# A change to a kernel

A Trainium2 kernel in raw Bass. Each change is traced through the code before it is run; then its result is given, and at the end why.

## The inputs

From the reference program:

~~~python
D_MODEL = 1024
BATCH = 1
SEQ = 1024
DEPTH = 1
CHUNK = 64
D_MIX = D_MODEL
ATTN_WIDTH = D_MIX // 2
HGRN_WIDTH = D_MIX - ATTN_WIDTH
ATTN_HEAD_DIM = 64
ATTN_HEADS = ATTN_WIDTH // ATTN_HEAD_DIM
HGRN_HEAD_DIM = 128
HGRN_HEADS = HGRN_WIDTH // HGRN_HEAD_DIM
LEFT_CHUNKS = 8
BAND = (LEFT_CHUNKS + 1) * CHUNK
REL_CLIP = 128
N_REL = 2 * REL_CLIP + 1
D_FF = 2816
RMS_EPS = 1e-6
PROJ_SIZES = (ATTN_WIDTH, ATTN_WIDTH, ATTN_WIDTH, HGRN_WIDTH, HGRN_WIDTH, HGRN_WIDTH, HGRN_WIDTH)
PROJ_COLS = sum(PROJ_SIZES)
PROJ_SPLITS = tuple(int(v) for v in np.cumsum(PROJ_SIZES)[:-1])
kernel_name = "hybrid_chunk_attn_hgrn2_macaron"
_drawn_inputs = setup_inputs
def setup_inputs(seed: int = 0) -> dict:
    key = jax.random.key(seed)
    ks = jax.random.split(key, 20)
    f32 = jnp.float32
    def w(k, shape, fan_in):
        return jax.random.normal(k, shape, f32) * (fan_in ** -0.5)
    def gain(k, shape):
        return 1.0 + 0.05 * jax.random.normal(k, shape, f32)
    return {
        "x": jax.random.normal(ks[0], (BATCH, SEQ, D_MODEL), f32),
        "ffn1_norm_g": gain(ks[1], (DEPTH, D_MODEL)),
        "ffn1_w_gate": w(ks[2], (DEPTH, D_MODEL, D_FF), D_MODEL),
        "ffn1_w_up": w(ks[3], (DEPTH, D_MODEL, D_FF), D_MODEL),
        "ffn1_w_down": w(ks[4], (DEPTH, D_FF, D_MODEL), D_FF),
        "mix_norm_g": gain(ks[5], (DEPTH, D_MODEL)),
        "w_in": w(ks[6], (DEPTH, D_MODEL, PROJ_COLS), D_MODEL),
        "attn_q_norm_g": gain(ks[7], (DEPTH, ATTN_HEAD_DIM)),
        "attn_k_norm_g": gain(ks[8], (DEPTH, ATTN_HEAD_DIM)),
        "attn_rel_bias": 0.1 * jax.random.normal(ks[9], (DEPTH, ATTN_HEADS, N_REL), f32),
        "hgrn_lower_bounds": 0.1 * jax.random.normal(ks[10], (DEPTH + 1, HGRN_WIDTH), f32),
        "hgrn_out_norm_g": gain(ks[11], (DEPTH, HGRN_HEAD_DIM)),
        "w_out": w(ks[12], (DEPTH, D_MIX, D_MODEL), D_MIX),
        "ffn2_norm_g": gain(ks[13], (DEPTH, D_MODEL)),
        "ffn2_w_gate": w(ks[14], (DEPTH, D_MODEL, D_FF), D_MODEL),
        "ffn2_w_up": w(ks[15], (DEPTH, D_MODEL, D_FF), D_MODEL),
        "ffn2_w_down": w(ks[16], (DEPTH, D_FF, D_MODEL), D_FF),
    }
def setup_inputs(seed=0):
    import zlib
    import numpy as np
    out = dict(_drawn_inputs(seed))
    spreads = {}
    factors = {'attn_q_norm_g': 8.0,
     'attn_k_norm_g': 8.0,
     'attn_rel_bias': 8.0,
     'hgrn_lower_bounds': 8.0,
     'hgrn_out_norm_g': 2.704,
     'ffn2_norm_g': 2.968}
    for name, (base, spread) in spreads.items():
        noise = np.random.default_rng([zlib.crc32(name.encode()), seed]).standard_normal(out[name].shape)
        drawn = base * np.exp(spread * noise) if base else spread * noise
        out[name] = __import__('jax').numpy.asarray(drawn.astype(out[name].dtype))
    for name, factor in factors.items():
        out[name] = (out[name] * factor).astype(out[name].dtype)
    return out
~~~

## The kernel

This version passes the check below. Parts that the changes do not touch are left out, as marked.

~~~python
from contextlib import ExitStack
import numpy as np
import concourse.bass as bass
from concourse import mybir
F32 = mybir.dt.float32
F32R = mybir.dt.float32r
U8 = mybir.dt.uint8
ALU = mybir.AluOpType
ACT = mybir.ActivationFunctionType
AX_X = mybir.AxisListType.X
P = 128
T = 1024
D = 1024
TT = T // P
KT = D // P
HALF = 512
# ... lines 17 to 19 left out
AH = 8
DH = 64
PROJ_OUTS = 8 * 7
HH = 4
CHUNK = 64
KEY_TILES = 5
BAND = KEY_TILES * P
# ... lines 27 to 30 left out
MASKED = -1.0e30
# ... lines 32 to 81 left out
UNITS = [[(7, 5, 0)], [(6, 5, 0)], [(5, 5, 0)], [(4, 5, 0)],
         [(3, 4, 0), (0, 1, 4 * P)], [(2, 3, 0), (1, 2, 3 * P)]]
NU = 2 * len(UNITS)
PAIRS = AH // 2
NV = NU * PAIRS
# ... lines 87 to 89 left out
OUT_STEPS = NU // 2
STEPS = NV // 2
CAT_ORDER = (4, 5, 6, 7, 0, 1, 2, 3)
def out_step(p, g):
    return OUT_STEPS * (p + 1) + (0 if g == 0 else 1 if p == PAIRS - 1 else 2)
def unit(v):
    return v // NU, v % 2, UNITS[(v % NU) // 2]
# ... lines 97 to 113 left out
def build(nc, x, ffn1_norm_g, ffn1_w_gate, ffn1_w_up, ffn1_w_down, mix_norm_g, w_in, attn_q_norm_g,
# ... lines 115 to 117 left out
    with ExitStack() as ctx:
        feat = nc.dram_tensor("feat_scratch", [2 * HH * P, T], F32, kind="Internal").ap()
        tok = nc.dram_tensor("tok_scratch", [T, 5, HALF], F32, kind="Internal").ap()
        ro_d = nc.dram_tensor("ro_scratch", [T, HALF], F32, kind="Internal").ap()
        bias_d = nc.dram_tensor("bias_scratch", [AH, P, BAND], F32, kind="Internal").ap()
        ext_d = nc.dram_tensor("ext_scratch", [AH, EXT], F32, kind="Internal").ap()
        hid_d = nc.dram_tensor("hid_scratch", [NPROD, NPAIR, P, HALF], F32, kind="Internal").ap()
        wd_d = nc.dram_tensor("wd_scratch", [4, NPAIR, P, HALF], F32, kind="Internal").ap()
        x_d = nc.dram_tensor("x_scratch", [T, D], F32, kind="Internal").ap()
        def keep(name, shape, dt=F32, where=ctx, side="left"):
            return where.enter_context(nc.sbuf_tensor(name, shape, dt, side=side))
        def sem(name):
            return ctx.enter_context(nc.semaphore(name))
        ident = keep("ident", [P, P])
        ss = keep("ss", [P, 3 * TT])
        rstd = keep("rstd", [P, 3 * TT])
        mhalf = keep("mhalf", [P, 16])
        lbs = keep("lbs", [P, 2, HH])
        lb = keep("lb", [P, 3, HH])
        gn = keep("gn", [P, P])
        qkg = keep("qkg", [P, 2])
        ssq = keep("ssq", [P, 2, 16])
        rsq = keep("rsq", [P, 2, 16])
        raw = keep("raw", [P, RING, 1024])
        whi = keep("whi", [P, RING, 1024], F32R)
# ... lines 143 to 158 left out
        with ExitStack() as c:
            hThi = keep("hThi", [P, KT, T], F32R, c)
            hTlo = keep("hTlo", [P, KT, T], F32R, c)
# ... lines 162 to 170 left out
        with ExitStack() as c:
            vin = keep("v_in", [P, 2, TT, P], where=c)
            qT = keep("qT", [P, 2, T], where=c)
            kT = keep("kT", [P, 2, T], where=c)
            bias = keep("bias", [P, 2, 2, BAND], where=c)
            S = keep("S", [P, SLOTS, BAND], where=c)
            Pr = keep("Pr", [P, SLOTS, BAND], where=c)
            PT = keep("PT", [P, SLOTS, BAND], where=c)
            used = 4 * (4 * T + 2 * TT * P + 4 * BAND + 3 * SLOTS * BAND)
            keep("clear_of_hT_and_y", [P, (4 * 2 * KT * T + 4 * 2 * D - used) // 4], where=c)
# ... lines 181 to 183 left out
            outT = keep("outT", [P, 2, T], where=c)
        with ExitStack() as c:
            fF = keep("fF", [P, T], where=c, side="right")
            fQ = keep("fQ", [P, T], where=c, side="right")
            hK = keep("hK", [P, T], where=c, side="right")
            hQ = keep("hQ", [P, T], where=c, side="right")
            hV = keep("hV", [P, TT, P], where=c, side="right")
            hG = keep("hG", [P, TT, P], where=c, side="right")
            tot = keep("tot", [P, T], where=c, side="right")
            aT = keep("aT", [P, T], where=c, side="right")
            kS = keep("kS", [P, TT, P], where=c, side="right")
            st = keep("st", [P, TT, P], where=c, side="right")
            mk = keep("mk", [P, (LEVELS - 1) * HALF], U8, c, "right")
            sso = keep("sso", [P, TT], where=c, side="right")
            rso = keep("rso", [P, TT], where=c, side="right")
        with ExitStack() as c:
# ... lines 200 to 205 stand in the diff
            return y[:, t % 2, :] if R == R_MIX else xs[:, t, :]
        def weight(buf, w, F):
            at = (w + 2 * F) % PLACES
            return buf[:, at // 2, at % 2 * HALF:(at % 2 + 1) * HALF]
        def raw_weight(w):
            e, i = WEIGHTS[w]
# ... lines 212 to 224 left out
        ps = ctx.enter_context(nc.psum_tensor("ps", [P, 8 * HALF], F32))
        def bank(b, n=HALF):
            return ps[:, b * HALF:b * HALF + n]
# ... lines 228 to 241 left out
        y_ready = sem("y_ready")
        turned = sem("turned")
# ... lines 244 to 279 left out
        proj_done = sem("proj_done")
        proj_evac = sem("proj_evac")
        proj_stored = [sem(f"proj_stored{s}") for s in range(2)]
# ... lines 283 to 308 left out
        rel_loaded = sem("rel_loaded")
        ext_step = sem("ext_step")
        ext_stored = sem("ext_stored")
        bias_stored = sem("bias_stored")
        qk_gain_loaded = sem("qk_gain_loaded")
# ... lines 314 to 321 stand in the diff
        qk_rstd = sem("qk_rstd")
        qk_normed = sem("qk_normed")
        qk_turned = sem("qk_turned")
        qkT_ready = sem("qkT_ready")
        unit_scores = sem("unit_scores")
# ... lines 327 to 331 left out
        unit_out = sem("unit_out")
# ... lines 333 to 337 left out
        pool_passed = sem("pool_passed")
        block = ctx.enter_context(nc.Block())
        def wait_PT(eng, v):
            if by_scalar(v):
                eng.wait_ge(PT_by_scalar, (v + 1) // 3)
# ... lines 343 to 349 stand in the diff
        def _(sp):
            def piece(m, adv, src, shape):
                if m >= RING:
                    sp.wait_ge(split_lo, m - RING + 1 + adv)
                else:
                    sp.wait_ge(piece_ready, NPIECE - 3 + m if m < 3 else NPIECE - 4)
# ... lines 356 to 358 left out
                sp.dma_start(dst, src).then_inc(raw_loaded[slot(m)], 16)
            def gate_up(F, e, w_gate, w_up):
                if e >= 2:
                    sp.wait_ge(w_ready, NW * F + (weight_no(e - 2, S4) if e > 2 else weight_no(0, 3)) + 1)
                elif F:
                    sp.wait_ge(split_lo, P_OUT + PIECES_OUT)
# ... lines 365 to 367 left out
                for r, w in enumerate((wg, wu)):
                    dst = raw[:, 2 * (e % 2) + r, :].rearrange("p (k c) -> p k c", k=KT)
                    sp.dma_start(dst, w[:, :, f * P:(f + 1) * P]).then_inc(gu_loaded[e % 2], 16)
            def load_down(F, k, w_down):
                if k:
                    sp.wait_ge(wd_stored, 64 * (NPAIR * F + k))
                else:
                    sp.wait_ge(t34_ready, 4 * F + 4)
                for half in range(2):
                    f = k + NPAIR * half
                    dst = wdb[:, 2 * half:2 * half + 2, :].rearrange("p a c -> p (a c)")
                    sp.dma_start(dst, w_down[0][f * P:(f + 1) * P, :]).then_inc(wd_loaded, 16)
            def store_down_sums(F, k):
                sp.wait_ge(wd_sums, 4 * (NPAIR * F + k) + 4)
                for a in range(4):
                    sp.dma_start(wd_d[a, k], wdb[:, a, :]).then_inc(wd_stored, 16)
            def store_hid(F, e, i):
                sp.wait_ge(hid_ready, 2 * FT * F + 2 * e + (2 if i == A22 else 1))
                sp.dma_start(hid_d[i, e // 2], hid[:, e % 2, 1 if i == A22 else 0, :])\
                  .then_inc(hid_stored[i], 16)
            def store_hid_sum(F, k, i):
                at = {S3: 1, S1: 2, S2: 3, S4: 4}[i]
                sp.wait_ge(hid_sums, 4 * (NPAIR * F + k) + at)
                src = {S3: hidS[:, :], S1: hid[:, 0, 1, :], S2: hid[:, 0, 0, :], S4: hid[:, 1, 0, :]}[i]
                sp.dma_start(hid_d[i, k], src).then_inc(hid_stored[i], 16)
            def down_piece(F, n, w_down):
                i, k = n // NPAIR, n % NPAIR
                if n >= RAW_RING:
                    sp.wait_ge(piece_ready, NPIECE * F + n - RAW_RING + 1)
                elif n < 2:
                    sp.wait_ge(w_ready, NW * F + weight_no(FT - 2, S4) + 1)
                elif n < 4:
                    sp.wait_ge(w_ready, NW * (F + 1))
                else:
                    sp.wait_ge(prod_done, SEQ * (F + 1))
                if k == 0:
                    sp.wait_ge(hid_stored[i], 16 * NPAIR * (F + 1))
                    if i == 1:
                        sp.wait_ge(wd_stored, 64 * NPAIR * (F + 1))
                dst = raw_piece(n)
                here = piece_loaded[n % RAW_RING]
                sp.dma_start(dst[:, 0:HALF], hid_d[i, k]).then_inc(here, 16)
# ... lines 410 to 414 left out
                sp.dma_start(dst[:, HALF:D], src).then_inc(here, 16)
            def ffn(F, w_gate, w_up, w_down, x_src):
# ... lines 417 to 438 left out
                for n in range(8, NPIECE):
                    down_piece(F, n, w_down)
                    if n >= 12 and n % 2 == 0 and (n - 12) // 2 < TT:
                        t = (n - 12) // 2
                        if t == 0:
                            for i in range(NPROD):
                                sp.wait_ge(hid_stored[i], 16 * NPAIR * (F + 1))
                        sp.dma_start(xs[:, t, :], x_src[t * P:(t + 1) * P, :]).then_inc(x_loaded[t], 16)
                    if F and n == 46:
                        for tt in range(4):
                            sp.wait_ge(taken, EVACS + 8 + tt + 1)
                            sp.dma_start(out[0, tt * P:(tt + 1) * P, 0:HALF], xs[:, tt, 0:HALF])\
                              .then_inc(out_stored, 16)
            for t in range(4):
                sp.dma_start(xs[:, t, :], x[0, t * P:(t + 1) * P, :]).then_inc(x_loaded[t], 16)
            gate_up(0, 0, ffn1_w_gate, ffn1_w_up)
            for t in range(4, TT):
                sp.dma_start(xs[:, t, :], x[0, t * P:(t + 1) * P, :]).then_inc(x_loaded[t], 16)
# ... lines 457 to 460 left out
                for q in range(4):
                    piece(n0 + q, adv, wi[q][:, :, ds(col, HALF)], 2)
            mix_group(3 * HALF, P_MIX, 0)
            with sp.Fori(0, 3) as n:
                mix_group(HALF * n + 4 * HALF, P_MIX + 4, 4 * n)
# ... lines 466 to 474 stand in the diff
                sp.wait_ge(x_added, TT + t + 1)
                sp.dma_start(x_d[t * P:(t + 1) * P, :], xs[:, t, :]).then_inc(x_saved[t], 16)
            ffn(1, ffn2_w_gate, ffn2_w_up, ffn2_w_down, x_d)
            for t in range(4, TT):
                sp.wait_ge(taken, EVACS + 20 + t - 4 + 1)
                sp.dma_start(out[0, t * P:(t + 1) * P, :], xs[:, t, :]).then_inc(out_stored, 16)
            for t in range(4):
                sp.wait_ge(taken, EVACS + 24 + t + 1)
                sp.dma_start(out[0, t * P:(t + 1) * P, HALF:D], xs[:, t, HALF:D]).then_inc(out_stored, 16)
            sp.wait_ge(out_stored, 16 * 12)
        @block.tensor
        def _(pe):
# ... lines 487 to 491 left out
            def turn_tile(R, t):
                r = TT * R + t
                if R == R_CAT:
                    if t == 0:
                        pe.wait_ge(head_out, 2 * PAIRS - 1)
# ... lines 497 to 501 left out
                else:
                    pe.wait_ge(y_ready, TT * norm_no(R) + t + 1)
# ... lines 504 to 519 left out
                for k in range(KT):
                    mm = pe.transpose(ps[:, c0 + k * P:c0 + (k + 1) * P],
                                      src[:, k * P:(k + 1) * P], ident[:, :])
                mm.then_inc(turned, 1)
# ... lines 524 to 601 left out
            def group(n0, advn, feature, hook):
                base = P_MIX + 4 * n0
                for o in range(8):
                    idx = 8 * n0 + o
                    if idx >= 4:
                        pe.wait_ge(proj_evac, idx - 3 + 8 * advn)
# ... lines 608 to 626 left out
                    mm.then_inc(proj_done, 1)
                    hook(2 * o + 1)
            def hgrn(j):
                def hook(at):
                    if at in LEVEL_AT:
                        L = LEVEL_AT[at]
                        pe.wait_ge(scaled, 9 * j + L + 1)
                        if L == 0:
                            pe.wait_ge(ro_ready, j + 1)
                            for c in range(TT):
                                mm = pe.matmul(ps[:, c * P:(c + 1) * P], hK[:, c * P:(c + 1) * P],
                                               fQ[:, c * P:(c + 1) * P], start=True, stop=True)
                        else:
# ... lines 640 to 644 left out
                            for c in range(TT):
                                mm = pe.matmul(
                                    ps[:, b * HALF + c * 64:b * HALF + (c + 1) * 64],
                                    hK[:, c * P:(c + 1) * P], q[:, c, :, 1, :], start=True, stop=True)
                        mm.then_inc(scores_done, 1)
                    elif at == TURN_AT:
                        pe.wait_ge(scaled, 9 * j + 9)
                        for c in range(TT):
                            mm = pe.transpose(ps[:, c * P:(c + 1) * P], hK[:, c * P:(c + 1) * P], ident[:, :])
                        mm.then_inc(k_turned, 1)
                    elif at == OUTER_AT:
# ... lines 656 to 658 left out
                        for c in range(TT - 1):
                            mm = pe.matmul(ps[:, 2 * HALF + c * P:2 * HALF + (c + 1) * P],
                                           kS[:, c, :], hV[:, c, :], start=True, stop=True)
                        mm.then_inc(outer_done, 1)
                    elif at == READ_AT:
                        pe.wait_ge(state_step, 7 * j + 7)
                        for c in range(TT):
                            dst = ps[:, c * P:(c + 1) * P]
# ... lines 667 to 683 left out
            with pe.Fori(0, HH - 1) as j:
                group(3, j, False, hgrn(j))
            def turn_qk(p, w, b):
                pe.wait_ge(qk_normed, 2 * p + w + 1)
                for t in range(TT):
                    mm = pe.transpose(ps[:, b * HALF + t * P:b * HALF + (t + 1) * P],
                                      (qin, kin)[w][:, t, :], ident[:, :])
                mm.then_inc(qk_turned, 2)
            last_head = hgrn(HH - 1)
            def last_hook(at):
                last_head(at)
                if at == OUTER_AT:
                    pe.wait_ge(proj_evac, 54)
                    turn_qk(0, 0, 4)
                if at == READ_AT:
                    turn_qk(0, 1, 2)
            group(3 + HH - 1, 0, False, last_hook)
            def scores(w):
                p, _, parts = unit(2 * w)
# ... lines 703 to 708 stand in the diff
                last = [None, None]
                for t, n, c0 in parts:
                    lo = (t - n + 1) * P
                    for c, m in ((c0, min(n * P, HALF - c0)), (HALF, c0 + n * P - HALF)):
# ... lines 713 to 719 stand in the diff
                last[0].then_inc(unit_scores, 1)
                last[1].then_inc(unit_scores, 1)
            def turn(v):
                pe.wait_ge(unit_exp, v + 1)
                if v:
                    wait_PT(pe, v - 1)
                else:
                    pe.wait_ge(qkT_ready, 2)
                for c in range(KEY_TILES):
                    mm = pe.transpose(ps[:, 4 * HALF + c * P:4 * HALF + (c + 1) * P],
                                      Pr[:, v % SLOTS, c * P:(c + 1) * P], ident[:, :])
                mm.then_inc(unit_turned, 1)
            def values(w):
                p, _, parts = unit(2 * w)
                wait_PT(pe, 2 * w)
                wait_PT(pe, 2 * w + 1)
                if 2 * w % NU == 0:
# ... lines 737 to 744 stand in the diff
                        for hd in range(2):
                            rows = slice(hd * DH, (hd + 1) * DH)
                            mm = pe.matmul(ps[rows, b:b + P], vin[:, p % 2, t - n + 1 + c, rows],
                                           PT[:, (2 * w + hd) % SLOTS, c0 + c * P:c0 + (c + 1) * P],
                                           start=(c == 0), stop=(c == n - 1))
                mm.then_inc(unit_out, 2)
            def wait_half_bank(what, p, n):
                if what == "qk":
                    if n:
                        pe.wait_ge(qkT_ready, 4 * p + n)
                    elif p > 1:
                        pe.wait_ge(head_out, 2 * (p - 2) + 2)
                elif n == 0:
                    if p < PAIRS - 1:
                        pe.wait_ge(qkT_ready, 4 * p + 8)
# ... lines 760 to 763 left out
            def turn_half(p, n):
                pe.wait_ge(qk_normed, 2 * p + n // 2 + 1)
                wait_half_bank("qk", p, n)
                for t in range(4):
                    mm = pe.transpose(ps[:, 7 * HALF + t * P:7 * HALF + (t + 1) * P],
                                      (qin, kin)[n // 2][:, 4 * (n % 2) + t, :], ident[:, :])
                mm.then_inc(qk_turned, 1)
            def turn_out(p, g):
                pe.wait_ge(outT_ready, NU * p + (NU - 4 if g == 0 else NU))
                wait_half_bank("out", p, g)
                for t in range(4):
                    c0 = (4 * (1 - g) + t) * P
                    b = 7 * HALF
                    mm = pe.transpose(ps[:, b + t * P:b + (t + 1) * P],
                                      outT[:, p % 2, c0:c0 + P], ident[:, :])
                mm.then_inc(out_turned, 1)
            def halves(w, place):
                p, step = w // OUT_STEPS, w % OUT_STEPS
                if place == 0:
                    for g in range(2):
                        for q in range(PAIRS - 1 if g else PAIRS):
                            if out_step(q, g) == w:
                                turn_out(q, g)
                if p + 1 < PAIRS:
# ... lines 788 to 803 left out
            turn_out(PAIRS - 1, 1)
            for h in range(2):
                for t in range(TT):
# ... lines 807 to 809 left out
                    if h == 0 and t == 1:
                        pe.wait_ge(head_out, 2 * PAIRS)
# ... lines 812 to 834 left out
        def _(act):
            def split(m, adv=0):
# ... lines 837 to 840 left out
                act.activation(whi[:, s, :], raw[:, s, :], ACT.Copy).then_inc(split_hi, 1)
            def square(R, t):
# ... lines 843 to 852 left out
                if R == R_FFN2 and t == 0:
                    act.wait_ge(qk_ss, 2 * PAIRS)
                act.activation(junk[:, :], xs[:, row, :], ACT.Square,
                               accum_out=ss[:, q:q + 1]).then_inc(ss_ready, 1)
            def hT_hi(R, t):
                r = TT * R + t
                act.wait_ge(turned, r + 1)
                c0 = turn_bank(R, t) * HALF
                if R == R_CAT:
                    if t == 0:
                        act.wait_ge(unit_out, NV)
# ... lines 864 to 866 left out
                src = ps[:, c0:c0 + D].rearrange("p (k c) -> p k c", k=KT)
                act.activation(hThi[:, :, t * P:(t + 1) * P], src, ACT.Copy).then_inc(hT_hi_ready, 1)
            def keep_turned(R, t):
                F = R // R_FFN2
                c0 = turn_bank(R, t) * HALF
                act.wait_ge(turned, TT * R + t + 1)
                act.activation(xs[:, t, :], ps[:, c0:c0 + D], ACT.Copy).then_inc(z_copied, 1)
# ... lines 874 to 876 left out
                act.activation(hThi[:, k0:KT, t * P:(t + 1) * P], src, ACT.Copy).then_inc(hT_hi_ready, 1)
            def t1_hi(F, j):
                act.wait_ge(t1_made, 4 * F + j + 1)
                act.activation(hThi[:, 0:4, HALF + j * P:HALF + (j + 1) * P],
                               xs[:, 4 + j, 0:HALF].rearrange("p (k c) -> p k c", k=4), ACT.Copy)\
                   .then_inc(t1_hi_ready, 1)
            def t2_hi(F, j):
                act.wait_ge(t2_made, 4 * F + j + 1)
                act.activation(hXhi[:, 8:12, j * P:(j + 1) * P],
                               xs[:, 4 + j, HALF:D].rearrange("p (k c) -> p k c", k=4), ACT.Copy)\
                   .then_inc(t2_hi_ready, 1)
            def t34_hi(F, j):
                act.wait_ge(t34_made, 4 * F + j + 1)
                act.activation(hXhi[:, 0:8, j * P:(j + 1) * P],
                               xs[:, j, :].rearrange("p (k c) -> p k c", k=8), ACT.Copy)\
                   .then_inc(t34_hi_ready, 1)
            def weight_hi(F, w):
# ... lines 894 to 902 left out
                act.activation(weight(whi, w, F), raw_weight(w), ACT.Copy).then_inc(w_hi_ready, 1)
            def keep_plain(F, i):
# ... lines 905 to 908 left out
                act.activation(dst, bank(PLAIN_BANK[i]), ACT.Copy).then_inc(plain_kept, 1)
            def keep_first(F, e):
# ... lines 911 to 915 left out
                act.activation(gu_s[:, e % 2, :], bank(4 * (e % 2)), ACT.Copy).then_inc(first_kept, 1)
# ... lines 917 to 940 left out
            def piece_hi(F, n):
# ... lines 942 to 947 left out
                act.activation(whi[:, s, :], raw_piece(n), ACT.Copy).then_inc(piece_hi_ready, 1)
            def loads_of(s):
                return (NPIECE - s + RAW_RING - 1) // RAW_RING
            def used(group, q, advn=0):
                if q < 3:
                    act.wait_ge(piece_used, 3 * group + q + 1 + 3 * advn)
                elif group < 7:
                    act.wait_ge(proj_done, 8 * group + 8 + 8 * advn)
                else:
                    act.wait_ge(row_done, 8 * (group - 7) + 8)
            act.dma_start(gain[:, :], ffn1_norm_g[0:1, :].to_broadcast([P, D])).then_inc(gain1_loaded, 16)
# ... lines 959 to 1009 left out
            def evac(n0, advn, o, func):
                idx = 8 * n0 + o
                act.wait_ge(proj_done, idx + 1 + 8 * advn)
                if idx >= 2:
                    act.wait_ge(proj_stored[o % 2], 16 * (idx // 2) + 64 * advn)
                if func == ACT.Sigmoid:
# ... lines 1016 to 1018 left out
                    act.activation(stage(o), stage(o), ACT.Identity, scale=lb[:, 1, f:f + 1],
                                   bias=lb[:, 0, f:f + 1]).then_inc(proj_evac, 1)
                else:
                    act.activation(stage(o), bank(4 + o % 4), func).then_inc(proj_evac, 1)
            def store(n0, advn, o, feature):
                idx = 8 * n0 + o
                act.wait_ge(proj_evac, idx + 1 + 8 * advn)
# ... lines 1026 to 1029 left out
                else:
                    dst = tok[o * P:(o + 1) * P, ds(n0 - 2 + advn, 1), :].rearrange("p a c -> p (a c)")
                act.dma_start(dst, stage(o)).then_inc(proj_stored[o % 2], 16)
            def group(n0, advn, func, feature=False, head=None, first_head=False, square_at=()):
                for o in range(7):
                    evac(n0, advn, o, func)
                    store(n0, advn, o, feature)
                    if o in square_at:
                        square_qk(0, square_at.index(o))
                if head is not None:
                    if not first_head:
                        act.wait_ge(ro_gated, head)
                    act.wait_ge(k_turned, head + 2)
                    act.activation(kS[:, :, :].rearrange("p a b -> p (a b)"), ps[:, 0:1024], ACT.Copy)\
                       .then_inc(k_rows, 1)
# ... lines 1045 to 1050 stand in the diff
                    act.wait_ge(read_done, head + 2)
                    act.wait_ge(read_ss, head + 1)
                    if square_at:
                        act.wait_ge(qk_ss, 2)
                    act.wait_ge(ss_ready, 2 * TT)
                    act.activation(junk[:, :], ps[:, 0:1024], ACT.Square).then_inc(read_sq, 1)
            def square_qk(p, w):
                act.wait_ge(qk_loaded[w], 16 * p + 16)
                if p == 0 and w == 0:
                    act.wait_ge(read_ss, HH)
                else:
# ... lines 1062 to 1067 stand in the diff
            act.wait_ge(lb_ready, 1)
            group(1, 0, ACT.Sigmoid, True)
            group(2, 0, ACT.Copy)
            group(3, 0, ACT.Silu, head=0, first_head=True)
# ... lines 1072 to 1081 stand in the diff
                act.activation((qT, kT)[w][:, p % 2, h * HALF:(h + 1) * HALF], bank(7), ACT.Copy,
                               scale=qkg[:, w:w + 1]).then_inc(qkT_ready, 1)
            def keep_out(w):
                p, _, parts = unit(2 * w)
                act.wait_ge(unit_out, 2 * w + 2)
                if p >= 2 and 2 * w % NU == 0:
                    act.wait_ge(out_turned, 2 * (p - 2) + 2)
                for q, (t, n, c0) in enumerate(parts):
# ... lines 1090 to 1098 stand in the diff
                    p, hd, parts = unit(v)
                    act.wait_ge(unit_max, v + 1)
                    if v >= SLOTS:
                        act.wait_ge(unit_turned, v - SLOTS + 1)
                    if p >= 2 and v % NU == 0:
                        act.wait_ge(rcp_ready, 2 * (p - 2) + 2)
                    for t, n, c0 in parts:
                        last = act.activation(Pr[:, v % SLOTS, c0:c0 + n * P], S[:, v % SLOTS, c0:c0 + n * P],
                                              ACT.Exp, scale=-1.0, bias=nmax[:, hd, t:t + 1],
                                              accum_out=psumr[:, p % 2, hd, t:t + 1])
                    last.then_inc(unit_exp, 1)
                if 2 <= v < NV + 2 and by_scalar(v - 2):
                    act.wait_ge(unit_turned, v - 1)
                    if v - 2 >= SLOTS:
                        act.wait_ge(unit_out, v - 1 - SLOTS)
                    act.activation(PT[:, (v - 2) % SLOTS, :], ps[:, 4 * HALF:4 * HALF + BAND], ACT.Copy)\
# ... lines 1115 to 1117 left out
                if v < NV - NU and v % NU in SQUARE_AT:
                    square_qk(v // NU + 1, SQUARE_AT.index(v % NU))
                if v < NV - NU:
                    for n in range(4):
                        if TURN_QK_AT[n][2] == v % NU:
                            take_half(v // NU + 1, n)
# ... lines 1124 to 1157 left out
        def _(dve):
# ... lines 1159 to 1163 left out
            def normalise(R, t):
# ... lines 1165 to 1171 left out
                if t >= 2 and R == R_MIX:
                    dve.wait_ge(turned, TT * R + t - 1)
# ... lines 1174 to 1176 left out
                dve.scalar_tensor_tensor(y_slot(R, t), xs[:, row, :], rstd[:, q:q + 1], gain[:, :],
                                         ALU.mult, ALU.mult).then_inc(y_ready, 1)
            def hT_lo(R, t):
# ... lines 1180 to 1187 left out
                src = xs[:, t, k0 * P:D] if R in (R_FFN1, R_FFN2) else ps[:, c0:c0 + D]
# ... lines 1189 to 1203 left out
            def t34(F, j):
                first = xs[:, j, :].rearrange("p (h c) -> p h c", h=2)
                dve.wait_ge(t2_made, 4 * F + j + 1)
                dve.tensor_tensor(first, xs[:, 4 + j, HALF:D].unsqueeze(1).to_broadcast([P, 2, HALF]), first,
# ... lines 1208 to 1227 left out
            def weight_sums(F, e):
# ... lines 1229 to 1233 left out
                else:
                    dve.wait_ge(y_ready, TT * norm_no(R_FFN2 if F else R_FFN1) + TT)
# ... lines 1236 to 1402 left out
            for L in range(LEVELS - 1):
                m = bass.AP(tot, L * 64, [list(tot[:, :].ap[0]), [0, TT], [1, 64]])
# ... lines 1405 to 1409 left out
            dve.tensor_copy(extrow[:, 0:n_far], relrow[:, N_REL - 1:N_REL].to_broadcast([AH, n_far]))\
# ... lines 1411 to 1413 left out
            dve.tensor_scalar(qkg[:, 0:1], qkg[:, 0:1], DH ** -0.5, None, ALU.mult).then_inc(qk_gain_ready, 1)
# ... lines 1415 to 1421 left out
            def head(j, prepare=None):
# ... lines 1423 to 1427 left out
                def keep_scores(L):
# ... lines 1429 to 1431 left out
                    if L == 0:
                        dst = aT[:, :].rearrange("p (c t) -> p c t", c=TT)
                        src = ps[:, 0:1024].rearrange("p (c t) -> p c t", c=TT)
# ... lines 1435 to 1451 left out
                before, size = fF[:, :], T
                used = 0
                for L in range(2, LEVELS + 1):
# ... lines 1455 to 1458 left out
                    nb = T // (2 * s)
                    after = tot[:, used:used + nb]
                    used += nb
                    dve.wait_ge(scores_done, 8 * j + L)
                    link(dve.tensor_tensor(kk[:, :, 0, :], kk[:, :, 0, :],
                                           tt[:, :, 1:2].to_broadcast([P, nb, s]), ALU.mult))
                    link(dve.tensor_tensor(qq[:, :, 1, :], qq[:, :, 1, :],
                                           tt[:, :, 0:1].to_broadcast([P, nb, s]), ALU.mult))
# ... lines 1467 to 1470 left out
                    if prepare and L >= 5:
                        prepare[L - 5]()
                dve.wait_ge(outer_done, j + 1)
                for c in range(TT - 1):
                    kv = ps[:, 2 * HALF + c * P:2 * HALF + (c + 1) * P]
# ... lines 1476 to 1478 left out
                        dve.wait_ge(state_step, 7 * j + c)
                        dve.scalar_tensor_tensor(st[:, c + 1, :], st[:, c, :], before[:, c:c + 1], kv,
                                                 ALU.mult, ALU.add).then_inc(state_step, 1)
                for q in range(4):
                    split(P_MIX + 16 + q, 4 * j)
# ... lines 1484 to 1495 stand in the diff
                head(j)
            def sum_qk(p, w):
                dve.wait_ge(qk_sq, 2 * p + w + 1)
                dve.tensor_reduce(ssq[:, w, :], junk[:, :].rearrange("p (g d) -> p g d", d=DH), AX_X,
                                  ALU.add).then_inc(qk_ss, 1)
            def norm_qk(p, w):
                dve.wait_ge(qk_rstd, 2 * p + w + 1)
                v = (qin, kin)[w].rearrange("p t (h d) -> p (t h) d", d=DH)
                r = rsq[:, w, :].unsqueeze(2).to_broadcast([P, 16, DH])
                dve.tensor_tensor(v, v, r, ALU.mult).then_inc(qk_normed, 1)
            head(HH - 1, [lambda: sum_qk(0, 0), lambda: norm_qk(0, 0), lambda: sum_qk(0, 1),
                          lambda: norm_qk(0, 1)])
            def head_output(p, g):
                tiles = slice(4 * (1 - g), 4 * (1 - g) + 4)
                dve.wait_ge(unit_exp, NU * p + (NU if g else NU - 4))
# ... lines 1511 to 1513 left out
                r = rcp[:, p % 2, :, tiles].rearrange("p h t -> p t h").unsqueeze(3).to_broadcast([P, 4, 2, DH])
                dve.tensor_tensor(cat[:, tiles, p * P:(p + 1) * P].rearrange("p t (h d) -> p t h d", d=DH),
                                  bank(7).rearrange("p (t h d) -> p t h d", t=4, d=DH), r, ALU.mult)\
                   .then_inc(head_out, 1)
            dve.wait_ge(proj_done, PROJ_OUTS)
            for v in range(NV + 4):
                if v < NV:
# ... lines 1521 to 1527 stand in the diff
                        b = score_bank(v) * HALF
                        last = dve.tensor_tensor_reduce(
                            S[:, v % SLOTS, c0:c0 + n * P], ps[:, b + c0:b + c0 + n * P],
# ... lines 1531 to 1536 stand in the diff
                        dve.wait_ge(unit_out, v - 1 - SLOTS)
                    dve.tensor_copy(PT[:, (v - 2) % SLOTS, :], ps[:, 4 * HALF:4 * HALF + BAND])\
                       .then_inc(PT_by_vector, 1)
                if v < NV - NU:
                    if v % NU in SUM_AT:
                        sum_qk(v // NU + 1, SUM_AT.index(v % NU))
                    if v % NU in NORM_AT:
                        norm_qk(v // NU + 1, NORM_AT.index(v % NU))
                for p in range(PAIRS):
                    for g in range(2):
                        if (p, g) != (PAIRS - 1, 1) and 2 * out_step(p, g) == v:
                            if p == 0 and g == 0:
                                dve.wait_ge(ro_stored, 16 * HH)
                            head_output(p, g)
            hT_lo(R_CAT, 0)
            head_output(PAIRS - 1, 1)
# ... lines 1553 to 1590 left out
            for n in range(8, SEQ):
                after_product(1, n)
            for n in range(NPIECE):
                down(1, n)
            for t in range(4):
                take(1, 6, t)
        @block.gpsimd
        def _(pool):
            pool.memset(mhalf[:, :], -0.5).then_inc(mhalf_set, 1)
            pool.wait_ge(mhalf_set, 1)
            def rms(R):
                for t in range(TT):
                    q = TT * norm_no(R) + t
                    pool.wait_ge(ss_ready, q + 1)
                    pool.tensor_scalar(rstd[:, q:q + 1], ss[:, q:q + 1], 1.0 / D, EPS, ALU.mult, ALU.add)\
                        .then_inc(var_ready, 1)
                    pool.wait_ge(var_ready, q + 1)
                    pool.tensor_tensor(rstd[:, q:q + 1], rstd[:, q:q + 1], mhalf[:, 0:1], ALU.pow)\
# ... lines 1609 to 1654 left out
            pool.dma_start(gn[:, :], hgrn_out_norm_g[0:1, :].to_broadcast([P, P])).then_inc(gn_loaded, 16)
            pool.dma_start(qkg[0:DH, 0:1], attn_q_norm_g.rearrange("a d -> d a"),
                           allow_slow_non_contiguous=True).then_inc(qk_gain_loaded, 16)
            pool.dma_start(qkg[DH:P, 0:1], attn_q_norm_g.rearrange("a d -> d a"),
                           allow_slow_non_contiguous=True).then_inc(qk_gain_loaded, 16)
            pool.dma_start(qkg[0:DH, 1:2], attn_k_norm_g.rearrange("a d -> d a"),
                           allow_slow_non_contiguous=True).then_inc(qk_gain_loaded, 16)
            pool.dma_start(qkg[DH:P, 1:2], attn_k_norm_g.rearrange("a d -> d a"),
# ... lines 1663 to 1665 left out
            pool.dma_start(gain[:, :], mix_norm_g[0:1, :].to_broadcast([P, D])).then_inc(gain_loaded, 16)
            u_adds(0)
            rms(R_MIX)
            def stored(n):
                for s in range(2):
                    pool.wait_ge(proj_stored[s], 64 * n)
# ... lines 1672 to 1674 left out
            def load_v(j):
                pool.dma_start(hV[:, :, :], tok[:, 0, ds(j * P, P)].rearrange("(t p) c -> p t c", p=P))\
                    .then_inc(v_loaded, 16)
            def load_g(j):
                pool.dma_start(hG[:, :, :], tok[:, 1, ds(j * P, P)].rearrange("(t p) c -> p t c", p=P))\
# ... lines 1680 to 1692 left out
                pool.wait_ge(gate_gained, j + 1)
                pool.tensor_tensor(hG[:, :, :], hG[:, :, :], kS[:, :, :], ALU.mult).then_inc(ro_gated, 1)
                pool.wait_ge(ro_gated, j + 1)
                pool.dma_start(ro_d[:, ds(j * P, P)].rearrange("(t p) c -> p t c", p=P), hG[:, :, :])\
                    .then_inc(ro_stored, 16)
# ... lines 1698 to 1703 stand in the diff
            pool.dma_start(ext_d, extrow).then_inc(ext_stored, 16)
# ... lines 1705 to 1710 stand in the diff
            load_v(0)
            with pool.Fori(0, HH - 1) as j:
                pool.wait_ge(scores_done, 8 * j + 1)
                pool.wait_ge(scaled, 9 * j + 3)
                load_fq(j + 1)
                read_rms(j)
                stored(4)
                load_g(j)
                pool.wait_ge(read_done, j + 2)
# ... lines 1720 to 1741 stand in the diff
                    pool.wait_ge(qk_ss, n + 1)
                    pool.tensor_scalar(rsq[:, w, :], ssq[:, w, :], 1.0 / DH, EPS, ALU.mult, ALU.add)\
                        .then_inc(qk_var, 1)
# ... lines 1745 to 1773 stand in the diff
                qk_rms(p)
            pool.wait_ge(qk_turned, 4 * PAIRS)
            pool.dma_start(gain[:, :], ffn2_norm_g[0:1, :].to_broadcast([P, D])).then_inc(gain_loaded, 16)
            rms(R_FFN2)
            ffn(1)
# ... lines 1779 to 1782 left out
def kernel(**inputs):
# ... lines 1784 to 1791 left out
    out = nc.dram_tensor("out", (1, T, D), F32, kind="ExternalOutput").ap()
# ... lines 1793 to 1795 left out
~~~

## The check

Each version is built for the chip and then run in the instruction-level simulator with its race detector on. The run must end, and the outputs must be finite and agree with the reference within bounds. A version can fail by a data race, a semaphore race, a deadlock, NaN or inf, wrong values, a read of memory that it has not written, or a refusal by the build. The simulator fills memory that was never written with NaN and refuses most reads of bytes that still belong to an earlier tile.

## Change 1, to the kernel above

~~~diff
--- before.py
+++ after.py
@@ -200,6 +200,7 @@
             cat = keep("cat", [P, TT, D], where=c, side="right")
         qin = y[:, 1, :].rearrange("p (t c) -> p t c", t=TT)
         kin = gain[:, :].rearrange("p (t c) -> p t c", t=TT)
+        masked = tot[0:CHUNK, HALF:HALF + CHUNK]
         relrow = aT[0:AH, 0:N_REL]
         extrow = kS[0:AH, :, :].rearrange("p a b -> p (a b)")[:, 0:EXT]
         def y_slot(R, t):
@@ -314,8 +315,8 @@
         qk_gain_ready = sem("qk_gain_ready")
         qk_loaded = [sem(f"{w}_loaded") for w in "qk"]
         av_loaded = [sem(f"av_loaded{p}") for p in range(2)]
-        bias_loaded = sem("bias_loaded")
-        bias_masked = sem("bias_masked")
+        bias_loaded = [sem(f"bias_loaded{p}") for p in range(2)]
+        mask_made = sem("mask_made")
         qk_sq = sem("qk_sq")
         qk_ss = sem("qk_ss")
         qk_var = sem("qk_var")
@@ -343,7 +344,7 @@
             else:
                 eng.wait_ge(PT_by_vector, v + 1 - (v + 1) // 3)
         def score_bank(v):
-            return 2 * ((v + 1) % 2)
+            return 6 if v == 1 else 2 * ((v + 1) % 2)
         def norm_no(R):
             return R if R < R_CAT else 2
         @block.sync
@@ -466,9 +467,43 @@
             with sp.Fori(0, 3) as n:
                 mix_group(HALF * n, P_MIX + 16, 4 * n)
             wo = w_out[0].rearrange("(q k p) c -> q p k c", p=P, k=2)
-            for h in range(2):
+            def out_pieces(h):
                 for q in range(4):
                     piece(P_OUT + 4 * h + q, 0, wo[q][:, :, h * HALF:(h + 1) * HALF], 2)
+            def stored(n):
+                for s in range(2):
+                    sp.wait_ge(proj_stored[s], 64 * n)
+            def load_qk(p):
+                for w in range(2):
+                    sp.dma_start((qin, kin)[w], tok[:, 2 + w, p * P:(p + 1) * P]
+                                 .rearrange("(t p) c -> p t c", p=P)).then_inc(qk_loaded[w], 16)
+            def load_bias(p):
+                sp.dma_start(bias[:, p % 2, :, :], bias_d[2 * p:2 * p + 2].rearrange("h t s -> t h s"))\
+                  .then_inc(bias_loaded[p % 2], 16)
+            def load_v(p):
+                sp.dma_start(vin[:, p % 2, :, :], tok[:, 4, p * P:(p + 1) * P]
+                             .rearrange("(t p) c -> p t c", p=P)).then_inc(av_loaded[p % 2], 16)
+            out_pieces(0)
+            stored(6)
+            sp.wait_ge(y_ready, 2 * TT)
+            sp.wait_ge(turned, 2 * TT)
+            load_qk(0)
+            sp.wait_ge(bias_stored, 48)
+            sp.wait_ge(proj_done, PROJ_OUTS)
+            load_bias(0)
+            load_bias(1)
+            sp.wait_ge(qk_turned, 4)
+            load_qk(1)
+            stored(7)
+            load_v(0)
+            load_v(1)
+            out_pieces(1)
+            for p in range(2, PAIRS):
+                sp.wait_ge(qk_turned, 4 * p)
+                load_qk(p)
+                sp.wait_ge(unit_out, NU * (p - 1))
+                load_bias(p)
+                load_v(p)
             for e in range(2):
                 gate_up(1, e, ffn2_w_gate, ffn2_w_up)
             for t in range(TT):
@@ -703,6 +738,8 @@
                 if w:
                     pe.wait_ge(unit_max, 2 * w)
                 else:
+                    pe.wait_ge(proj_evac, PROJ_OUTS)
+                if w == 1:
                     pe.wait_ge(ro_ready, HH + 1)
                 if 2 * w % NU == 0:
                     pe.wait_ge(qkT_ready, 4 * p + 4)
@@ -713,7 +750,7 @@
                         if c >= c0 and m > 0:
                             for hd in range(2):
                                 rows = slice(hd * DH, (hd + 1) * DH)
-                                b = score_bank(hd) * HALF
+                                b = score_bank(2 * w + hd) * HALF
                                 last[hd] = pe.matmul(ps[:, b + c:b + c + m], qT[rows, p % 2, t * P:(t + 1) * P],
                                                      kT[rows, p % 2, lo + c - c0:lo + c - c0 + m],
                                                      start=True, stop=True)
@@ -737,8 +774,6 @@
                     pe.wait_ge(av_loaded[p % 2], 16 + 16 * (p // 2))
                 if w:
                     pe.wait_ge(outT_ready, 2 * w)
-                else:
-                    pe.wait_ge(proj_evac, PROJ_OUTS)
                 for q, (t, n, c0) in enumerate(parts):
                     b = 6 * HALF + q * P
                     for c in range(n):
@@ -1045,6 +1080,10 @@
                 for q in range(4):
                     used(n0, q, advn)
                     split(P_MIX + 4 * n0 + 4 + q, 4 * advn)
+                    if q == 2 and square_at:
+                        act.wait_ge(proj_done, PROJ_OUTS)
+                        act.wait_ge(qk_gain_ready, 1)
+                        take_qk(0, 4)
                 evac(n0, advn, 7, func)
                 store(n0, advn, 7, feature)
                 if head is not None:
@@ -1062,6 +1101,10 @@
                     act.wait_ge(qk_ss, 2 * p + w)
                 act.activation(junk[:, :], (qin, kin)[w].rearrange("p a b -> p (a b)"),
                                ACT.Square).then_inc(qk_sq, 1)
+            def take_qk(w, b):
+                act.wait_ge(qk_turned, 2 * w + 2)
+                act.activation((qT, kT)[w][:, 0, :], ps[:, b * HALF:b * HALF + T], ACT.Copy,
+                               scale=qkg[:, w:w + 1]).then_inc(qkT_ready, 2)
             group(0, 0, ACT.Silu, True)
             act.wait_ge(lb_diff, 1)
             act.activation(lb[:, 0, :], lb[:, 2, :], ACT.Sigmoid).then_inc(lb_sig, 1)
@@ -1072,10 +1115,6 @@
             with act.Fori(1, HH - 1) as j:
                 group(3, j, ACT.Copy, head=j)
             group(3 + HH - 1, 0, ACT.Copy, head=HH - 1, square_at=(2, 4))
-            def take_qk(w, b):
-                act.wait_ge(qk_turned, 2 * w + 2)
-                act.activation((qT, kT)[w][:, 0, :], ps[:, b * HALF:b * HALF + T], ACT.Copy,
-                               scale=qkg[:, w:w + 1]).then_inc(qkT_ready, 2)
             def take_half(p, n):
                 w, h = n // 2, n % 2
                 act.wait_ge(qk_turned, 4 * p + n + 1)
@@ -1090,9 +1129,6 @@
                     b = 6 * HALF + q * P
                     last = act.activation(outT[:, p % 2, t * P:(t + 1) * P], ps[:, b:b + P], ACT.Copy)
                 last.then_inc(outT_ready, 2)
-            act.wait_ge(proj_done, PROJ_OUTS)
-            act.wait_ge(qk_gain_ready, 1)
-            take_qk(0, 4)
             take_qk(1, 2)
             for v in range(NV + 4):
                 if v < NV:
@@ -1484,12 +1520,16 @@
                 dve.wait_ge(read_sq, j + 1)
                 dve.tensor_reduce(sso[:, :], junk[:, :].rearrange("p (c v) -> p c v", c=TT), AX_X,
                                   ALU.add).then_inc(read_ss, 1)
+                if not prepare:
+                    read_out(j)
+            def read_out(j):
                 dve.wait_ge(read_rstd, j + 1)
                 dve.tensor_tensor(kS[:, :, :], ps[:, 0:1024].rearrange("p (c v) -> p c v", c=TT),
                                   rso[:, :].unsqueeze(2).to_broadcast([P, TT, P]), ALU.mult)\
                    .then_inc(ro_ready, 1)
             per_head = 1 + 3 * 7
             dve.wait_ge(ext_stored, 16)
+            dve.wait_ge(bias_stored, 48)
             dve.nop().then_inc(read_ss, 1)
             dve.nop().then_inc(ro_ready, 1)
             with dve.Fori(0, HH - 1) as j:
@@ -1521,7 +1561,7 @@
                     p, hd, parts = unit(v)
                     dve.wait_ge(unit_scores, v + 1)
                     if v % NU == 0:
-                        dve.wait_ge(bias_masked, 4 * p + 4)
+                        dve.wait_ge(bias_loaded[p % 2], 16 + 16 * (p // 2))
                     if v >= SLOTS:
                         dve.wait_ge(unit_exp, v - SLOTS + 1)
                     for t, n, c0 in parts:
@@ -1531,6 +1571,8 @@
                             bias[:, p % 2, hd, BAND - n * P:BAND], -1.0, 3.0e38, ALU.add, ALU.min,
                             nmax[:, hd, t:t + 1])
                     last.then_inc(unit_max, 1)
+                if v == 1:
+                    read_out(HH - 1)
                 if 2 <= v < NV + 2 and not by_scalar(v - 2):
                     dve.wait_ge(unit_turned, v - 1)
                     if v - 2 >= SLOTS:
@@ -1698,6 +1740,7 @@
             pool.wait_ge(taken, EVACS)
             pool.wait_ge(piece_ready, NPIECE)
             pool.wait_ge(u_added, 12)
+            pool.memset(masked, MASKED).then_inc(mask_made, 1)
             pool.dma_start(tot[:, 0:(LEVELS - 1) * 64], masks).then_inc(mask_loaded, 16)
             pool.dma_start(relrow, attn_rel_bias[0]).then_inc(rel_loaded, 16)
             pool.wait_ge(ext_step, 3)
@@ -1705,6 +1748,13 @@
             pool.wait_ge(ext_stored, 16)
             skew = bass.AP(ext_d.tensor, P - 1, [[EXT, AH], [-1, P], [1, BAND]])
             pool.dma_start(bias_d, skew).then_inc(bias_stored, 16)
+            pool.wait_ge(mask_made, 1)
+            pool.wait_ge(bias_stored, 16)
+            corner = masked.unsqueeze(1).to_broadcast([CHUNK, AH, CHUNK])
+            pool.dma_start(bias_d[:, CHUNK:P, 0:CHUNK].rearrange("h t s -> t h s"), corner)\
+                .then_inc(bias_stored, 16)
+            pool.dma_start(bias_d[:, 0:CHUNK, BAND - CHUNK:BAND].rearrange("h t s -> t h s"), corner)\
+                .then_inc(bias_stored, 16)
             stored(2)
             load_fq(0)
             stored(3)
@@ -1720,22 +1770,6 @@
                 load_v(j + 1)
                 finish(j)
                 pool.wait_ge(ro_stored, 16 * j + 16)
-            def load_qk(p):
-                for w in range(2):
-                    pool.dma_start((qin, kin)[w], tok[:, 2 + w, p * P:(p + 1) * P]
-                                   .rearrange("(t p) c -> p t c", p=P)).then_inc(qk_loaded[w], 16)
-            def load_bias(p):
-                pool.dma_start(bias[:, p % 2, :, :], bias_d[2 * p:2 * p + 2].rearrange("h t s -> t h s"))\
-                    .then_inc(bias_loaded, 16)
-            def load_v(p):
-                pool.dma_start(vin[:, p % 2, :, :], tok[:, 4, p * P:(p + 1) * P]
-                               .rearrange("(t p) c -> p t c", p=P)).then_inc(av_loaded[p % 2], 16)
-            def mask_bias(p):
-                pool.wait_ge(bias_loaded, 16 * p + 16)
-                for hd in range(2):
-                    pool.memset(bias[CHUNK:P, p % 2, hd, 0:CHUNK], MASKED).then_inc(bias_masked, 1)
-                    pool.memset(bias[0:CHUNK, p % 2, hd, BAND - CHUNK:BAND], MASKED).then_inc(bias_masked, 1)
-                pool.wait_ge(bias_masked, 4 * p + 4)
             def qk_rms(p):
                 for w in range(2):
                     n = 2 * p + w
@@ -1745,29 +1779,13 @@
                     pool.wait_ge(qk_var, n + 1)
                     pool.tensor_tensor(rsq[:, w, :], rsq[:, w, :], mhalf[:, 0:16], ALU.pow).then_inc(qk_rstd, 1)
             stored(6)
-            pool.wait_ge(y_ready, 2 * TT)
-            pool.wait_ge(turned, 2 * TT)
-            load_qk(0)
             load_g(HH - 1)
             qk_rms(0)
-            pool.wait_ge(bias_stored, 16)
-            pool.wait_ge(proj_done, PROJ_OUTS)
-            load_bias(0)
             read_rms(HH - 1)
-            stored(7)
-            load_v(0)
             pool.wait_ge(read_rstd, HH)
-            mask_bias(0)
             finish(HH - 1)
             for p in range(1, PAIRS):
-                pool.wait_ge(qk_turned, 4 * p)
-                load_qk(p)
-                if p >= 2:
-                    pool.wait_ge(unit_out, NU * (p - 1))
-                load_bias(p)
-                load_v(p)
-                mask_bias(p)
-                if p == 1:
+                if p == 2:
                     pool.wait_ge(ro_stored, 16 * HH)
                     pool.dma_start(cat[:, :, HALF:D], ro_d.rearrange("(t p) c -> p t c", p=P))\
                         .then_inc(cat_loaded, 16)
~~~

### Trace

1. Hunks in order.
- `masked = tot[0:CHUNK, HALF:HALF+CHUNK]` is a new name: partitions 0-63, columns 512-575 of `tot`.
- `bias_loaded` becomes a pair, `bias_masked` goes, `mask_made` arrives.
- `score_bank(1)` becomes 6 (was 0).
- SP takes over the loads of q, k, bias and v. The second four w_out pieces move behind `load_v(1)`.
- PE `scores(0)` waits `proj_evac` 56. The `ro_ready` wait moves to w == 1, and `values(0)` loses its `proj_evac` wait.
- ACT `take_qk(0, 4)` moves into the last group, after split q == 2.
- DVE `read_out(HH-1)` moves behind v == 1. DVE also waits `bias_stored` 48 before the heads.
- Pool writes the mask corners into `bias_d`, drops its loads and memsets, and loads `cat` at p == 2.

2. Does the mask reach the same entries? Removed: rows 64-127 × columns 0-63, and rows 0-63 × columns 576-639, for each head. Added: `bias_d[:, CHUNK:P, 0:CHUNK]` and `bias_d[:, 0:CHUNK, BAND-CHUNK:BAND]`, with BAND = 640. The source is [64, 8 with step 0, 64] and the destination rearranged is [64, 8, 64]. The source partition is dim 0 and a source may repeat, while every destination element is named once. The two corners are disjoint. Same entries, now for all 8 heads.

3. Is the corner source stable? The memset incs `mask_made`, and `pool.wait_ge(mask_made, 1)` stands before the DMAs. The masks DMA fills `tot[:, 0:(LEVELS-1)*64]`. `prepare` has four entries indexed by L-5 with L up to LEVELS, so LEVELS = 8 and the end is 448, below 512. The heads on DVE overwrite `tot` through `used`, and the new `dve.wait_ge(bias_stored, 48)` keeps head(0) behind both corner reads. The memset shares the guards `taken`, `piece_ready` and `u_added` with the masks DMA; earlier tenants of columns 512-575 are in left-out lines.

4. Is `bias_stored` sound? The skew store gives 16, Pool waits 16, then two corner DMAs share the semaphore. Nobody waits 32; DVE and SP wait 48, the full total. The corners are issued after the skew data landed, so the write-after-write in `bias_d` is ordered. As the Trainium skill's DMA page states, only the full count means landed, and 48 is that.

5. SP loads. `stored(6)` needs 384 on each `proj_stored`. `evac` idx waits `16*(idx//2)` before another store on that semaphore is made, so store 25 cannot fill in for 24. tok slots 2 and 3 come from groups 4 and 5, covered by 6; slot 4 comes from group 6, covered by `stored(7)`. `load_qk(0)` overwrites `gain` and `y` after `y_ready` 16 and `turned` 16. `load_bias(0)`, `load_bias(1)`, `load_v(0)` and `load_v(1)` all follow `proj_done` 56, which ends PE's reads of hThi/hTlo under them.
For p = 2: `qk_turned` 8, then `unit_out` 12, which means pair 0 is finished, and bias slot 0 and vin slot 0 are free. For p = 3: 12 and 24. The DVE wait `16 + 16*(p//2)` on `bias_loaded[p%2]` gives 16, 16, 32, 32, with one load in flight per semaphore.

6. Can SP's order stall anyone? `out_pieces(0)` is issued first, so ACT's splits of P_OUT+0..3 in group 6 have data. Group 6 squares q at o == 2 and needs `qk_loaded[0]` 16, for which SP needs groups 0-5 stored. `out_pieces(1)` needs splits made in head 3, and those need no SP load that is not already issued by then. Nothing printed consumes P_OUT+4..7 ahead of SP's own wait for `unit_out`; lines 1124-1157 are left out.

7. ACT `take_qk(0, 4)` inside group 6: a cycle? At that point evacs o = 0..6 are issued, `proj_evac` 55. PE output 55 needs `proj_evac` 52, so `proj_done` 56 comes. `k_rows` is made before the splits, so the OUTER_AT hook is not blocked by this move. `qk_turned` 2 needs `proj_evac` 54 and `qk_normed` 1. The latter comes from DVE at L = 6, needing Pool's `qk_rms(0)`, which needs `qk_ss` 1, which needs the square at o == 2, already issued. DVE's later split of the fourth piece needs ACT's q == 3, which follows `take_qk`; `norm_qk(0,0)` precedes it in DVE order. No cycle. qT overlays hThi, and `act.wait_ge(proj_done, PROJ_OUTS)` covers that write. Banks 4, 5 are not rewritten by `turn(0)` until `qkT_ready` 2.

8. Scores of v = 0 and 1. v = 0 goes to banks 2-3, v = 1 to 6-7, with 5 tiles: columns 3072-3711, inside 4096. v = 2 goes to bank 2 and v = 3 to bank 0. Bank 2 last held k transposes, evacuated at `qkT_ready` 4, which `scores(0)` waits. Banks 6-7 held outputs 54 and 55, evacuated at `proj_evac` 56, also waited. The two row tiles (heads) are in different banks. Banks 0-1 keep the last read result until DVE `read_out(3)`, and PE touches them first in `scores(1)`, after `ro_ready` 5: one nop plus heads 0..3.

9. Who rewrites banks 6-7? `values(0)` writes bank 6 after `wait_PT` for v = 1. That copy follows `unit_turned`, `unit_exp` 2 and so `unit_max` 2, DVE's read. The first `turn_half(1, 0)` writes bank 7, and `wait_half_bank` has no wait for n = 0, p = 1. The other wait inside `turn_half` is `qk_normed` 3, made by DVE in iteration NORM_AT[0]. If that index is at least 1, it stands after the v = 1 reduction in the same iteration order. The value of NORM_AT is left out; index 0 would be needed for harm. `turn_out` starts at step 6.

10. `read_out(3)` at v == 1: does Pool block? Pool runs `qk_rms(0)`, `read_rms(3)`, then `finish(3)`, which needs `ro_ready` 5. DVE reaches that after `unit_scores` 2, for which PE needs `qkT_ready` 4, and `bias_loaded[0]` from SP; none needs Pool further. `qk_rms(1)` follows `finish(3)`. A norm in v = 1 stands after `read_out` in the code, so only NORM_AT[0] = 0 could block. kS was last read by PE before `outer_done` 4, already waited. `rso` has no later writer before this read. `read_out` is defined before `head` is first called.

11. `cat` at p == 2 waits `ro_stored` 64, so hG and the head buffers beneath are finished. DVE's first write of `cat`, at v = 12, has its own `ro_stored` wait. The final `gain` load waits `qk_turned` 16, so kin is free. The junk reduction for head 3 still precedes `unit_max` 1, and ACT's `square_qk(1, 0)` comes after that.

12. Weighing. No printed line shows a race, a cycle or a missing writer. The riskiest new access is the v = 1 score in banks 6-7. Its write is closed by `pe.wait_ge(proj_evac, PROJ_OUTS)`, its reuse of bank 6 by `wait_PT(pe, 2 * w + 1)`, and of bank 7 by `qk_normed`, given a NORM_AT of 1 or more. The remainder is that unseen constant and earlier tenants under `masked`. The forecast is a pass.

Verdict before the run: it passes the check (chance of passing: 84 in 100).

### Result

The version passed the check.

## Why change 1 passed

A near version failed with a semaphore race:

~~~text
SemaphoreRace: DVE (I-15048) waits for semaphore $229 bias_loaded >= 16, which can be met by SP (I-728) (incremented it to 16) and also by SP (I-729) (incremented it to 32): on hardware the wait may pass after either.
~~~

From that version to this one (the hunks that bear on the fault; 6 others are left out):

~~~diff
--- before.py
+++ after.py
@@ -316,5 +316,5 @@
         qk_loaded = [sem(f"{w}_loaded") for w in "qk"]
         av_loaded = [sem(f"av_loaded{p}") for p in range(2)]
-        bias_loaded = sem("bias_loaded")
+        bias_loaded = [sem(f"bias_loaded{p}") for p in range(2)]
         mask_made = sem("mask_made")
         qk_sq = sem("qk_sq")
@@ -480,5 +480,5 @@
             def load_bias(p):
                 sp.dma_start(bias[:, p % 2, :, :], bias_d[2 * p:2 * p + 2].rearrange("h t s -> t h s"))\
-                  .then_inc(bias_loaded, 16)
+                  .then_inc(bias_loaded[p % 2], 16)
             def load_v(p):
                 sp.dma_start(vin[:, p % 2, :, :], tok[:, 4, p * P:(p + 1) * P]
@@ -1561,5 +1562,5 @@
                     dve.wait_ge(unit_scores, v + 1)
                     if v % NU == 0:
-                        dve.wait_ge(bias_loaded, 16 * p + 16)
+                        dve.wait_ge(bias_loaded[p % 2], 16 + 16 * (p // 2))
                     if v >= SLOTS:
                         dve.wait_ge(unit_exp, v - SLOTS + 1)
~~~

The easiest break is the pair of bias loads. SP now issues `load_bias(0)` and `load_bias(1)` with no wait between them, so two transfers can be in flight together.

In the near version both incremented the single `bias_loaded`, while DVE waited for `16 * p + 16`, which is 16 at pair 0. The message names that wait (DVE I-15048) and both increments (SP I-728, to 16, and SP I-729, to 32). The Trainium skill's page "DMA: Bandwidth & Descriptors" gives the same rule: engines finish independently, so increments of a second transfer on a shared semaphore can fill the count before the first has landed. DVE could then read `bias[:, 0]` stale.

This version increments `bias_loaded[p % 2]` and waits `16 + 16 * (p // 2)`, giving 16, 16, 32, 32. The next load on each semaphore, p = 2 or 3, is issued only after `sp.wait_ge(unit_out, NU * (p - 1))`, 12 or 24, which follows DVE's earlier wait. One load per semaphore is therefore in flight.

The kernel before the change also shared one `bias_loaded`. There Pool ran `mask_bias(0)`, with `pool.wait_ge(bias_loaded, 16 * p + 16)`, before it issued `load_bias(1)`.

On a chip. No chip run of this version is shown, and a pass in the simulator leaves that open.

The trace in hindsight. The forecast was right. Step 5 decided it: it listed the waits 16, 16, 32, 32 and ended on "one load in flight per semaphore", exactly what the near version lacked.

Step 9 left the value of NORM_AT open, step 3 the earlier tenants under `masked`, and step 6 lines 1124-1157. The pass settles these for the simulator only. Step 9's harm also looks excluded by order: the third `qk_rstd` comes from `qk_rms(1)`, behind `finish(HH - 1)`, which by step 10 needs the fifth `ro_ready`, made after the v = 1 reduction; that wait stands in left-out lines.

To carry over. When loads move to a queue that issues two of them back to back, check that each in-flight buffer that is waited for on its own has its own semaphore, and that the next load on that semaphore is ordered after the wait for the previous count or after the increments which that wait counted.
